# A change to a kernel

A Trainium2 kernel in Tile. Each change is traced through the code before it is run; then its result is given, and at the end why.

## The inputs

From the reference program:

~~~python
D_MODEL = 1024
BATCH = 1
SEQ = 1024
DEPTH = 2
DEC_BATCH = 1
DEC_SEQ = 32
PAST_LEN = 256
CHUNK = 64
N_A = DEPTH // 2
N_B = DEPTH - N_A
POOL_WINDOWS = (2, 4, 8, 16)
POOL_GROUP = D_MODEL // 8
POOL_WIDTH = 4 * POOL_GROUP
POOL_HIST = max(POOL_WINDOWS) - 1
N_DIFF_HEADS = 4
DIFF_HEAD_DIM = D_MODEL // 16
DIFF_V_DIM = 2 * DIFF_HEAD_DIM
DIFF_Q_WIDTH = N_DIFF_HEADS * 2 * DIFF_HEAD_DIM
DIFF_OUT_WIDTH = N_DIFF_HEADS * DIFF_V_DIM
N_MEM = 256
N_MEM_HEADS = 4
MEM_HEAD_DIM = D_MODEL // 8
MEM_WIDTH = N_MEM_HEADS * MEM_HEAD_DIM
MIX_IN = POOL_WIDTH + MEM_WIDTH
MIX_OUT = POOL_WIDTH + MEM_WIDTH
D_FF = 4 * D_MODEL
Q_BLOCK = 128
EPS = 1e-6
kernel_name = "yoco_pool_diffattn_streaming_step"
_drawn_inputs = setup_inputs
def setup_inputs(seed: int = 0) -> dict:
    key = jax.random.key(seed)
    ks = iter(jax.random.split(key, 32))
    f32 = jnp.float32
    nrm = lambda shape, s=1.0: jax.random.normal(next(ks), shape, f32) * s
    gain = lambda shape: 1.0 + 0.05 * jax.random.normal(next(ks), shape, f32)
    return {
        "x_prompt": nrm((BATCH, SEQ, D_MODEL)),
        "x_sample": nrm((DEC_BATCH, DEC_SEQ, D_MODEL)),
        "mem_prompt": nrm((BATCH, N_MEM, D_MODEL)),
        "cache_k": nrm((DEC_BATCH, PAST_LEN, N_DIFF_HEADS, DIFF_V_DIM)),
        "cache_v": nrm((DEC_BATCH, PAST_LEN, N_DIFF_HEADS, DIFF_V_DIM)),
        "cache_mem_k": nrm((DEPTH, DEC_BATCH, N_MEM, N_MEM_HEADS, MEM_HEAD_DIM)),
        "cache_mem_v": nrm((DEPTH, DEC_BATCH, N_MEM, N_MEM_HEADS, MEM_HEAD_DIM)),
        "state_pool": nrm((N_A, DEC_BATCH, POOL_HIST, POOL_WIDTH)),
        "g_attn": gain((DEPTH, D_MODEL)),
        "w_in": nrm((DEPTH, D_MODEL, MIX_IN), D_MODEL ** -0.5),
        "w_out": nrm((DEPTH, MIX_OUT, D_MODEL), MIX_OUT ** -0.5),
        "g_mem": gain((DEPTH, D_MODEL)),
        "w_mem_kv": nrm((DEPTH, D_MODEL, 2 * MEM_WIDTH), D_MODEL ** -0.5),
        "g_ffn": gain((DEPTH, D_MODEL)),
        "w_ff1": nrm((DEPTH, D_MODEL, D_FF), D_MODEL ** -0.5),
        "w_ff2": nrm((DEPTH, D_FF, D_MODEL), D_FF ** -0.5),
        "w_pool": nrm((N_A, 4, POOL_GROUP, POOL_GROUP), POOL_GROUP ** -0.5),
        "pool_scale": gain((N_A, POOL_WIDTH)),
        "lambda_qk": nrm((N_B, 4, DIFF_HEAD_DIM), 0.1),
        "g_subln": gain((N_B, DIFF_V_DIM)),
        "g_kv": gain((D_MODEL,)),
        "w_kv": nrm((D_MODEL, 2 * N_DIFF_HEADS * DIFF_V_DIM), D_MODEL ** -0.5),
        "g_final": gain((D_MODEL,)),
    }
def setup_inputs(seed=0):
    import zlib
    import numpy as np
    out = dict(_drawn_inputs(seed))
    spreads = {}
    factors = {'g_subln': 4.257}
    for name, (base, spread) in spreads.items():
        noise = np.random.default_rng([zlib.crc32(name.encode()), seed]).standard_normal(out[name].shape)
        drawn = base * np.exp(spread * noise) if base else spread * noise
        out[name] = __import__('jax').numpy.asarray(drawn.astype(out[name].dtype))
    for name, factor in factors.items():
        out[name] = (out[name] * factor).astype(out[name].dtype)
    return out
~~~

## The kernel

This version passes the check below. Parts that the changes do not touch are left out, as marked.

~~~python
import math
from contextlib import ExitStack
import numpy as np
import concourse.bass as bass
import concourse.tile as tile
from concourse import mybir
F32 = mybir.dt.float32
F32R = mybir.dt.float32r
AF = mybir.ActivationFunctionType
ALU = mybir.AluOpType
AX = mybir.AxisListType
D = 1024
SEQ = 1024
NS = 32
NT = SEQ + NS
GW = 352
# ... lines 17 to 19 left out
EPS = 1e-6
LAM_INIT = 0.8 - 0.6 * math.exp(-0.3)
SLOPES = [2.0 ** (-2 * (h + 1)) for h in range(4)]
SC_MEM = 128.0 ** -0.5
SC_DIFF = 64.0 ** -0.5
NB = 16
NW = 8
NRAW = 6
NWB = 14
# ... lines 29 to 34 stand in the diff
class Kern:
    def __init__(self, ctx, tc, t):
        self.ctx, self.tc, self.nc, self.t = ctx, tc, tc.nc, t
    def mm3(self, ps, ah, al, bh, bl, first, last, more=False):
        mm = self.nc.tensor.matmul
        mm(ps, lhsT=ah, rhs=bh, start=first, stop=False, skip_group_check=more)
        mm(ps, lhsT=ah, rhs=bl, start=False, stop=False, skip_group_check=more)
        self.last_mm = mm(ps, lhsT=al, rhs=bh, start=False, stop=last, skip_group_check=more)
    def split(self, hi, lo, src, lo_eng=None):
        self.nc.scalar.copy(hi, src)
        (lo_eng or self.nc.vector).tensor_tensor(lo, src, hi.bitcast(F32), ALU.subtract)
# ... lines 46 to 70 left out
    def raw_tile(self, src):
        raw = self.wpool.tile([128, 4, 128], F32, tag="wraw", name="wraw", bufs=NRAW)
        self.nc.sync.dma_start(raw.rearrange("p a b -> p (a b)"), src)
        return raw
    def weight_load(self):
        if self.wstop:
            return
        w = next(self.wlist, None)
        if w is None:
            self.wstop = True
# ... lines 81 to 89 stand in the diff
    def weight_split(self):
        nc = self.nc
        if not self.wraw:
            self.weight_load()
        if not self.wraw:
            return
        raws, gcol, eng = self.wraw.pop(0)
        if gcol is not None:
            for a, raw in enumerate(raws):
                g = self.gains[:, gcol + 4 * a:gcol + 4 * a + 4].unsqueeze(2).broadcast_to([128, 4, 128])
                nc.gpsimd.tensor_tensor(raw, raw, g, ALU.mult)
        self.wready.append([self.part(raw, eng) for raw in raws])
    def weight(self):
        while len(self.wready) < 1 + self.ahead:
            n = len(self.wready)
            self.weight_split()
            if len(self.wready) == n:
                break
        return self.wready.pop(0)
    def dense(self, ps, W, g, turn=False):
        steps = self.g_dense(ps, W, g)
        with self.tc.issue_after(self.last_mm.ins) if turn else ExitStack():
            next(steps)
        for _ in steps:
            pass
    def g_dense(self, ps, W, g, chunks=range(C)):
        for c in chunks:
            hi, lo = W[c // 4]
            self.mm3(ps, hi[:, c % 4, :], lo[:, c % 4, :], self.xh[g][:, c, :], self.xl[g][:, c, :],
# ... lines 119 to 122 left out
    def stile(self):
        return self.xtile() if self.xbanks else self.sctile()[:, :512]
    def xtile(self):
        return self.psum.tile([128, 512], F32, tag="xb", name="xb", bufs=4)
    def banks(self, xbanks):
# ... lines 128 to 131 left out
        self.psum_pool = self.tc.tile_pool(name=f"ps{self.n_pools}", bufs=1, space=bass.MemoryType.PSUM, reuse_waits="tile")
        self.psum = self.psum_pool.__enter__()
    def mmtile(self):
        return self.psum.tile([128, 512], F32, tag="mm", name="mm", bufs=2)
# ... lines 136 to 139 left out
    def alloc_x(self, g):
        h = self.xpool.tile([128, C, GW], F32R, tag=f"xh{g}", name=f"xh{g}")
        l = self.xpool.tile([128, C, GW], F32R, tag=f"xl{g}", name=f"xl{g}")
        self.xh[g], self.xl[g] = h, l
    def after(self, tiles, fn):
        self.pend.append([tiles, fn])
    def tick(self):
        due = [x for x in self.pend if x[0] <= 1]
        self.pend = [[n - 1, fn] for n, fn in self.pend if n > 1]
        for _, fn in due:
            fn()
    def sumsq_add(self, acc, x, first, pool, N=GW, tag="sq", eng=None):
        nc = self.nc
        if first:
# ... lines 154 to 157 left out
        (eng or nc.vector).tensor_tensor(acc, acc, sq, ALU.add)
    def rstd(self, acc, n, r, pool=None, tile=None, out=False):
# ... lines 160 to 162 left out
        acc = acc if isinstance(acc, list) else [acc]
        for i, part in enumerate(acc):
            nc.tensor.matmul(ps, lhsT=self.ones, rhs=part, start=i == 0, stop=i == len(acc) - 1)
        y = (pool or self.base).tile([128, N], F32, tag="rs_y", name="rs_y", bufs=1)
# ... lines 167 to 169 left out
        nc.vector.scalar_tensor_tensor(r, ps, n * EPS, r, ALU.add, ALU.mult)
        nc.vector.tensor_scalar(r, r, -0.5 / n, 1.5, ALU.mult, ALU.add)
        nc.vector.tensor_tensor(ps if out else r, r, y, ALU.mult)
        return ps
    def new_rs(self, g):
        self.rs[g] = self.xpool.tile([128, GW], F32, tag=f"rs{g}", name=f"rs{g}")
        return self.rs[g]
    def take(self, x, g, c, gcol=None, pool=(1, 3, 5)):
        h, lo = self.xh[g][:, c, :], self.xl[g][:, c, :]
        if gcol is None:
            self.split(h, lo, x, self.nc.gpsimd if c in pool else self.nc.vector)
            return
        gain = self.gains[:, gcol + c:gcol + c + 1]
        self.nc.scalar.mul(h, x, gain)
        self.nc.vector.scalar_tensor_tensor(lo, x, gain, h.bitcast(F32), ALU.mult, ALU.subtract)
    def setup(self):
        nc, t, ctx, tc = self.nc, self.t, self.ctx, self.tc
        self.done = set()
        self.pu, self.pend, self.last_exp, self.last_add = {}, [], None, None
        self.wlist, self.wraw, self.wready, self.ahead, self.wstop = self.weights(), [], [], 1, False
# ... lines 190 to 196 stand in the diff
        self.gains = b.tile([128, 69], F32, name="gains")
        self.ones = b.tile([128, 128], F32, name="ones")
        nc.vector.memset(self.ones, 1.0)
        self.epsc = b.tile([128, 1], F32, name="epsc")
        nc.vector.memset(self.epsc, EPS)
        self.kscr = [[self.dram.tile([128, 256], F32, name=f"kscr{l}{h}") for h in range(4)] for l in range(2)]
        self.vscr = [[self.dram.tile([128, 2, 128], F32, name=f"vscr{l}{h}") for h in range(4)] for l in range(2)]
        self.oscr = [[self.dram.tile([128, NT], F32, name=f"oscr{l}{c}") for c in range(8)] for l in range(2)]
        self.xscr = [self.dram.tile([128, C, GW], F32, name=f"xscr{g}") for g in range(NG)]
    def setup_late(self, b):
# ... lines 207 to 210 left out
        self.claim(b, (("os", 512, 2),))
# ... lines 212 to 224 left out
        nc.vector.tensor_reduce(sm, pr, AX.X, ALU.add)
# ... lines 226 to 228 left out
        nc.vector.tensor_scalar(self.lam, ex[:, 0:1], ex[:, 1:2], LAM_INIT, ALU.subtract, ALU.add)
# ... lines 230 to 234 left out
    def mem_rstd(self, p):
        self.mr = p.tile([128, 256], F32, tag="mr", name="mr")
        acc = p.tile([128, 256], F32, tag="mks", name="macc", bufs=2)
        for c in range(C):
            self.sumsq_add(acc, self.mx[:, c, :], c == 0, p, 256, "mvs", self.nc.gpsimd)
        self.rstd(acc, D, self.mr)
    def mem_gain(self, l, p):
        for _ in self.mem_gains(l, p):
            pass
# ... lines 244 to 257 left out
    def mem_kv(self, l, j, p):
        nc, t = self.nc, self.t
        W = self.weight()
        ps = self.dntile()[:, :256]
        for c in range(C):
            hi, lo = W[c // 4]
            self.mm3(ps, hi[:, c % 4, :], lo[:, c % 4, :], self.mh[:, c, :], self.ml[:, c, :], c == 0, c == C - 1)
# ... lines 265 to 273 left out
    def mem_v(self, l, j, s, p):
# ... lines 275 to 278 left out
        s2 = p.tile([128, 2, 128], F32, tag="mvs", name="mvs", bufs=2)
        nc.scalar.copy(s2.rearrange("p a b -> p (a b)"), pt)
        nc.sync.dma_start(t["mem_v"][l, j - 4], s2)
        nc.sync.dma_start(self.vscr[l][j - 4], s2)
    def mem_project(self, l, h, p, out, qs, gate=()):
        nc = self.nc
        W = self.weight()
# ... lines 286 to 288 left out
        for g in range(NG):
            ps = self.dntile()[:, :GW]
            yield from self.g_dense(ps, W, g)
            qf = p.tile([128, GW], F32, tag="qf", name="qf", bufs=2)
            nc.vector.tensor_tensor(qf, ps, self.rs[g], ALU.mult)
            for a, lo, hi in ((0, 0, 512), (1, 512, SEQ)):
                lo, hi = max(lo, g * GW), min(hi, (g + 1) * GW)
                if lo < hi:
                    s = slice(lo - 512 * a, hi - 512 * a)
                    self.split(q[a][:, 0, s], q[a][:, 1, s], qf[:, lo - g * GW:hi - g * GW], nc.gpsimd)
# ... lines 299 to 301 left out
    def mem_load_kv(self, l, h, p):
# ... lines 303 to 307 left out
        self.split(k[:, 0], k[:, 1], kr)
        vr = p.tile([128, 2, 128], F32, tag="mkr", name="mvr", bufs=1)
        nc.sync.dma_start(vr, self.vscr[l][h])
        self.split(v[:, 0], v[:, 1], vr)
        return k, v
    def mem_scores(self, p, kv, q, key):
# ... lines 314 to 326 left out
        self.done.add(key)
        yield 0.33
    def mem_values(self, l, h, half, p, kv, pr):
# ... lines 330 to 332 left out
        for a in range(2):
# ... lines 334 to 337 left out
            ph = p.tile([128, 512], F32R, tag="aTh", name="aTh", bufs=2)
            pl = p.tile([128, 512], F32R, tag="aTl", name="aTl", bufs=2)
            self.split(ph, pl, pt)
            parts.append((ph, pl))
            yield 0.6
        po = self.mmtile()
        for a in range(2):
            self.mm3(po, v[:, 0, a], v[:, 1, a], parts[a][0], parts[a][1], a == 0, a == 1)
            yield 0.65
        if h < 3:
            o = p.tile([128, 512], F32, tag="os", name="mo", bufs=2)
            nc.scalar.copy(o, po)
            nc.sync.dma_start(self.oscr[l][4 + h][:, 512 * half:512 * half + 512], o)
            self.done.add(("o", l, h, half))
            return
        for g in range(NG):
            a, b = max(512 * half, g * GW), min(512 * half + 512, (g + 1) * GW)
            if a < b:
                s = slice(a - g * GW, b - g * GW)
                self.split(self.xh[g][:, C - 1, s], self.xl[g][:, C - 1, s], po[:, a - 512 * half:b - 512 * half])
    def mem_sample(self, l, p, qs):
# ... lines 359 to 365 left out
        self.done.add(("m", l, "s"))
# ... lines 367 to 375 left out
        nc.scalar.copy(aT, pt)
        yield from self.wait(2)
        po = self.mmtile()[:, :128]
        for h in range(4):
            for a in range(2):
                b = 128 * a + NS * h
                nc.tensor.matmul(po[:, NS * h:NS * h + NS], lhsT=vc[:, h, a, :], rhs=aT[:, b:b + NS],
                                 start=a == 0, stop=a == 1)
        o = p.tile([128, 4, NS], F32, tag="os", name="oss", bufs=2)
        nc.scalar.copy(o.rearrange("p a b -> p (a b)"), po)
# ... lines 386 to 388 left out
        self.split(self.xh[2][:, C - 1, s], self.xl[2][:, C - 1, s], o[:, 3, :])
        self.done.add(("o", l, "s"))
        yield 0.6
    def mem_unit(self, l, p, fill, qq, sample):
        for h in range(4):
# ... lines 394 to 397 left out
            if h == 3:
                self.need(fill, self.done, ("x", l))
# ... lines 400 to 404 left out
    def until(self, key):
        while key not in self.done:
            yield None
    def wait(self, w):
        while w > 0:
            yield 1.0
            w -= 1.0
    def drive(self, units, fill, ratio):
        self.queue, self.side, self.round = [], [], 0
        for unit in units:
            while self.step(unit, fill, ratio):
                pass
        idle = iter(())
        while self.queue or self.side:
            self.step(idle, fill, ratio)
    def step(self, unit, fill, ratio):
        w = next(unit, None)
        alive = w is not None
        owed = w or 0.0
        while self.queue and self.queue[0][0] <= self.round:
            t = next(self.queue[0][1], None)
            if t is None:
                self.queue.pop(0)
# ... lines 428 to 430 left out
        for x in list(self.side):
            t = next(x, None)
# ... lines 433 to 438 left out
        while owed > 0:
            t = next(fill, -1.0)
# ... lines 441 to 444 left out
    def weave(self, main, other):
        for i, w in enumerate(main):
# ... lines 447 to 449 left out
        for _ in other:
# ... lines 451 to 457 left out
        while k not in where:
            t = next(fill, 0.0)
            assert t is not None or k in where
    def softmax(self, p, sc, P, n, W, scale, tag="pA3"):
# ... lines 462 to 489 left out
    def pool_project(self, g, p):
        W = self.weight()
# ... lines 492 to 495 left out
    def pool_diff(self, g, p, U, out):
# ... lines 497 to 503 left out
        for k in range(g + 1):
            lo, sh = (2 << k) - 1, 1 << k
# ... lines 506 to 521 left out
        for lo, hi in ((0, 512), (512, SEQ)):
# ... lines 523 to 537 left out
    def mix0(self, U, mp):
        nc, t = self.nc, self.t
        with self.tc.tile_pool(name="att0", bufs=1, reuse_waits="tile") as p:
# ... lines 541 to 553 left out
    def claim(self, p, tags):
        for tag, n, bufs in tags:
            p.tile([128, n], F32, tag=tag, name=tag, bufs=bufs)
# ... lines 557 to 586 left out
    def diff_project(self, h, p, out, smp):
        nc, t = self.nc, self.t
        W = self.weight()
# ... lines 590 to 595 left out
        W = self.weight()
# ... lines 597 to 604 left out
        W = self.weight()
        Q = []
        for g in range(NG):
# ... lines 608 to 611 left out
            lo, end = g * GW, min((g + 1) * GW, SEQ)
            if h:
                yield from self.until(("s", h - 1, (end - 1) // 256))
            while lo < end:
                n = lo // 256
                hi = min(end, 256 * (n + 1))
# ... lines 618 to 621 left out
                for c in range(2):
                    b = slice(64 * c, 64 * c + 64)
                    self.split(q[b, c, 0, s], q[b, c, 1, s], qf[b, lo - g * GW:hi - g * GW], nc.gpsimd)
                lo = hi
                if hi == 256 * (n + 1):
# ... lines 627 to 633 left out
    def diff_keys(self, h, d, p, smp):
# ... lines 635 to 638 left out
        for a in range(4):
            s = slice(256 * a, 256 * a + 256)
            nc.scalar.copy(KS[0:64, 0, s], kst[0:64, s])
            nc.scalar.copy(KS[64:128, 1, s], kst[64:128, s])
# ... lines 643 to 646 left out
    def diff_vals(self, h, d, p, smp):
# ... lines 648 to 651 left out
        for b in range(2):
# ... lines 653 to 656 left out
            self.split(V[:, 0, 4 * b:4 * b + 4, :].rearrange("p a b -> p (a b)"),
# ... lines 658 to 661 left out
        nc.scalar.copy(smp["v"][:, h, :], pt[:NS, :128])
        self.done.add(("v", h))
        yield 0.3
    def combine(self, p, P, W, p0, p1, r0, lr1):
        nc = self.nc
        nc.scalar.mul(p1[:P, :W], p1[:P, :W], lr1)
        nc.vector.scalar_tensor_tensor(p0[:P, :W], p0[:P, :W], r0, p1[:P, :W], ALU.mult, ALU.subtract)
    def diff_scores(self, h, pair, p, d, A):
# ... lines 670 to 673 left out
        for i in (2 * pair, 2 * pair + 1):
# ... lines 675 to 678 left out
            for c in range(2):
# ... lines 680 to 691 left out
                if c:
                    pr = p.tile([128, Wk], F32, tag="p1", name="pr", bufs=1)
# ... lines 694 to 705 left out
            A.append(prs[0])
            if i % 2:
                self.done.add(("s", h, pair))
            yield 0.33 * (pair + 1)
    def diff_values(self, h, pair, p, d, A):
# ... lines 711 to 713 left out
        po = None
        for kk in range(0, nk + 2, 2):
            if kk:
                if po is None:
                    po = self.mmtile()[:, :256]
                for a in range(2):
                    k = kk - 2 + a
                    self.mm3(po, V[:, 0, k, :], V[:, 1, k, :], ah[:, 256 * a:256 * a + 256],
                             al[:, 256 * a:256 * a + 256], k == 0, k == nk - 1)
            if kk < nk:
                pt = self.mmtile()
                for a in range(2):
                    for i in range(2):
                        k = 128 * (kk + a)
                        nc.tensor.transpose(pt[:, 256 * a + 128 * i:256 * a + 128 * i + 128], A[i][:, k:k + 128],
# ... lines 729 to 731 left out
                self.split(ah, al, pt)
                yield 0.9
        of = p.tile([128, 256], F32, tag="of", name="of", bufs=2)
        nc.scalar.copy(of, po)
# ... lines 736 to 748 left out
    def diff_sample(self, p, smp):
# ... lines 750 to 764 left out
        nc.vector.tensor_tensor(sb.rearrange("p (a b) -> p a b", a=2),
                                sc.rearrange("p (a b) -> p a b", a=2)[:, :, :288],
                                self.dists.unsqueeze(1).broadcast_to([128, 2, 288]), ALU.add)
# ... lines 768 to 776 left out
        nc.scalar.copy(aT[:, :256], pt[:, :256])
        nc.scalar.copy(aT[:NS, 256:], pt[:NS, 256:384])
        yield from self.wait(2)
        po = self.mmtile()[:, :128]
        for h in range(4):
            o = po[:, NS * h:NS * h + NS]
# ... lines 783 to 787 left out
        of = p.tile([128, 128], F32, tag="of", name="ofs", bufs=2)
        nc.scalar.copy(of, po)
# ... lines 790 to 794 left out
    def diff_unit(self, p, fill, dd, smp):
        for h in range(4):
# ... lines 797 to 802 left out
            for pair in range(4):
                A = []
                yield from self.backlog(2)
                yield from self.diff_scores(h, pair, p, d, A)
                self.later(3, self.diff_values(h, pair, p, d, A))
        self.side.append(self.diff_sample(p, smp))
    def mix1(self):
        self.nq, self.nmk = 4, 1
        with self.tc.tile_pool(name="attd", bufs=1, reuse_waits="tile") as self.pd, \
                self.tc.tile_pool(name="att1", bufs=1, reuse_waits="tile") as p:
            dd, qq = {}, {}
            self.qp = p
            self.claim(self.pd, (("kst", NT, 1), ("vst", NT, 1), ("ks", 2 * SEQ, 1), ("v", 2 * SEQ, 1), ("pA2", 768, 2),
                                 ("std", 8, 4), ("pad", 672, 1)))
            self.claim(p, (("q", 1024, self.nq), ("qf", GW, 2), ("st", 16, 4), ("pA3", 1024, 2), ("aTh", 512, 2),
                           ("aTl", 512, 2), ("mkr", 256, 1), ("mk", 512, 1), ("pad", 128, 1)))
            self.setup_late(p)
            self.claim(p, (("mv", 512, 1), ("p1", 1024, 1), ("rs_y", 256, 1), ("rs_r", 256, 1), ("sq", 256, 1),
# ... lines 821 to 836 left out
    def new_x(self, l):
        for g in range(NG):
            self.alloc_x(g)
        self.done.add(("x", l))
    def open_tiles(self, l):
        W = self.W = {}
        self.open = []
        for c in range(C - 1):
# ... lines 845 to 848 left out
            if c < 3:
                W[c] = self.weight()
        places = [(0, 0), (0, 1), (0, 2), (1, 0), (1, 1), (1, 2)]
        for n, (g, j) in enumerate(places):
# ... lines 853 to 857 left out
            yield from self.g_dense(ps, W[j], g, range(C - 1))
    def head(self, l, c):
        for g in range(NG):
            o = self.wpool.tile([128, 512], F32, tag="wraw", name="o", bufs=NRAW)[:, :GW]
            self.nc.sync.dma_start(o, self.oscr[l][c][:, g * GW:(g + 1) * GW])
            self.take(o, g, c, pool=())
    def tail(self, l):
        nc, t = self.nc, self.t
        xin = t["xT"] if l == 0 else self.xscr
        with self.tc.tile_pool(name=f"s{l}", bufs=1, reuse_waits="tile") as sp, \
                self.tc.tile_pool(name=f"ff{l}", bufs=1, reuse_waits="tile") as p:
            self.claim(sp, tuple((f"s{g}", C * GW, 1) for g in range(NG)))
            x = [p.tile([128, C, GW], F32, name=f"x{g}") for g in range(NG)]
            acc = [self.sum_tile(p, g) for g in range(NG)]
            self.claim(p, (("sq", GW, 2),))
            for g in range(NG):
# ... lines 874 to 885 stand in the diff
    def bank(self):
        self.turn += 1
        return (self.mmtile, self.mmtile, self.dntile, self.dntile)[self.turn % 4]()[:, :GW]
    def project(self, l, sp, p, po, x, acc):
        nc = self.nc
        self.turn = -1
# ... lines 892 to 898 stand in the diff
                pass
            added(g, j, ps)
# ... lines 901 to 908 stand in the diff
                self.dense(ps, W[j], g, True)
                added(g, j, ps)
# ... lines 911 to 929 stand in the diff
        return out
    def operand(self, name, pool, tag):
        self.X[name] = pool.tile([128, 2, 4, GW], F32R, tag=tag, name=name)
    def put(self, name, s, src, pool=False):
        self.split(self.X[name][:, 0, s, :], self.X[name][:, 1, s, :], src[:, s, :], self.nc.gpsimd if pool else None)
    def normed(self, l, g, x, half, po):
        out = po.tile([128, 4, GW], F32, tag="xf", name="xf", bufs=4)
        for c in range(0, 4, 2):
            for i in (c, c + 1):
                self.norm(l, g, x, 4 * half + i, out[:, i, :])
            yield out, slice(c, c + 2)
    def operands0(self, l, sp, po, x, acc):
        self.rs[0] = self.rstd(acc, D, self.new_rs(0), out=True)
        self.X, self.x0 = {}, []
        for half, name in enumerate(("B11", "B21")):
            self.operand(name, sp, f"s{half}")
            for out, s in self.normed(l, 0, x, half, po):
# ... lines 947 to 985 stand in the diff
            at = STEPS * (b + 1) + LAG
            self.plan_weights("r", b, at, (-14, -12, -5, -4), (2, 4, 11, 10), (
                ("A11", -7), ("A12", -4), ("S2", 9), ("S3", 13), ("S1", 14), ("S4", 17), ("A21", 24), ("A22", 26)))
# ... lines 989 to 1002 stand in the diff
                self.pos()
                if self.at > STEPS + LAG:
                    next(second, None)
        for _ in second:
            pass
# ... lines 1008 to 1014 stand in the diff
    def job(self, at, fn):
        self.jobs.append((at, fn))
    def pos(self):
        self.at += 1
        while self.jobs and self.jobs[0][0] <= self.at:
            self.jobs.pop(0)[1]()
    def block(self, kind, b, k):
        u, i = (k % 2, k // 2) if kind == "a" else (k // 2, k % 2)
        src = self.t["w_ff1" if kind == "a" else "w_ff2"][32 * self.l + 2 * b + i]
        self.raws[kind, b, k] = self.raw_tile(src[:, 512 * u:512 * u + 512])
    def plan_weights(self, kind, b, at, loads, sums, parts):
        nc = self.nc
        S = {}
        def raw(k):
            return self.raws[kind, b, k]
        def add(k):
            S[k] = S[2] if k == 4 else self.ph.tile([128, 4, 128], F32, tag="ws", name="ws", bufs=3)
            x, y, op = ((2, 3, ALU.add), (1, 0, ALU.subtract), (0, 2, ALU.subtract), (1, 2, ALU.subtract))[k - 1]
            x = S[1] if k == 2 else raw(x)
            y = S[2] if k == 4 else raw(y)
            nc.vector.tensor_tensor(S[k], x, y, op)
# ... lines 1036 to 1047 stand in the diff
            self.job(at + o, lambda k=k: add(k + 1))
        for k, o in parts:
            self.job(at + o, lambda k=k: part(k))
    def low(self, kind, k):
        return self.nc.vector
    def role(self, k, b=0):
# ... lines 1054 to 1060 stand in the diff
        h = h or self.role(k, b)
        self.nc.scalar.activation(h, src, AF.Relu)
        self.nc.scalar.activation(h, h, AF.Square)
        self.H[b][k] = h
    def steps(self, ps, b, a, x, first=True, last=True, more=False):
        hi, lo = self.A["a", b, a]
        for c in range(4):
            if isinstance(x, int):
                bh, bl = self.xh[2][:, 4 * x + c, :], self.xl[2][:, 4 * x + c, :]
            else:
                bh, bl = self.X[x][:, 0, c, :], self.X[x][:, 1, c, :]
            self.mm3(ps, hi[:, c, :], lo[:, c, :], bh, bl, first and c == 0, last and c == 3, more)
            yield
    def onto(self, ps, b, a, x):
        yield from self.steps(ps, b, a, x, first=False, more=True)
    def plain(self, ps, b, i):
        for n in (0, 1) if i == 1 else (1, 0):
            yield from self.steps(ps, b, f"A{i}{n + 1}", n, n == i - 1, n != i - 1)
        self.hidden(b, f"G{i}", ps)
    def copy(self, k, ps):
        out = self.role(k)
# ... lines 1082 to 1088 stand in the diff
        u, z = self.D[b % 2], self.D[1 - b % 2]
        self.H[b] = {}
        yield from self.steps(u, b, "A11", "B11")
        p1 = self.copy("p1", u)
        yield from self.plain(z, b, 1)
        yield from self.onto(u, b, "S2", "T2")
        u2 = self.copy("u2", u)
        yield from self.steps(z, b, "A12", "B21")
        self.sum_of(b, "B11", p1, z)
        yield from self.onto(u, b, "S3", "T3")
        u3 = self.copy("u3", u)
        yield from self.steps(z, b, "S1", "T1")
        self.sum_of(b, "B22", u3, z)
        yield from self.onto(u, b, "A22", "T4")
        self.hidden(b, "B21", u)
        yield from self.onto(z, b, "S4", "B22")
# ... lines 1105 to 1137 stand in the diff
        self.H[b][k, "p"] = hi, lo
    def plan_hidden(self, b, at):
        def sub(out, a, c):
            h = self.H[b]
            h[out] = self.role(out)
            self.nc.gpsimd.tensor_tensor(h[out], h[a], h[c], ALU.subtract)
        for k, o in (("B11", -7), ("G1", -3), ("G2", -2), ("B22", 4), ("B21", 5), ("T2", 9), ("T1", 13), ("T3", 14),
                     ("T4", 33)):
            self.job(at + o, lambda k=k: self.hidden_part(b, k))
        for o, out, a, c in ((-27, "T1", "B12", "B11"), (-25, "T2", "B22", "T1"), (-23, "T3", "B22", "B12"),
                             (2, "T4", "B21", "T2")):
            self.job(at + o, lambda out=out, a=a, c=c: sub(out, a, c))
    def ff2_pair(self, b, x):
        nc = self.nc
        H = self.H[b]
        X = [self.xtile()[:, :GW] for _ in range(4)]
        def add(g, j, u, ps):
            xj = x[g][:, j + 4 * u, :]
            nc.vector.tensor_tensor(xj, xj, ps, ALU.add)
        def product(ps, a, k, j, first=True, last=True, more=False):
            hi, lo = self.A["r", b, a]
            self.mm3(ps, hi[:, j, :], lo[:, j, :], *H[k, "p"], first, last, more)
        def chain(a, k, j, g, u, first=False):
            product(X[j], a, k, j, first, True, not first)
            yield
            add(g, j, u, X[j])
        def plain(u, a1, a2, j):
            ps = self.mmtile()[:, :GW]
            product(ps, a1, "G1", j, True, False)
            yield
            product(ps, a2, "G2", j, False, True)
            yield
            add(2, j, u, ps)
        for j in range(4):
            yield from chain("A11", "B11", j, 0, 0, True)
        for j in range(4):
            yield from plain(0, "A11", "A12", j)
        for j in range(4):
            ps = self.mmtile()[:, :GW]
            product(ps, "A12", "B21", j)
            yield
            add(0, j, 0, ps)
        for j in range(4):
            yield from chain("S2", "T2", j, 1, 0)
        Y = {}
        for n, j in ((1, 0), (0, 0), (1, 1), (0, 1), (2, 0), (0, 2), (2, 1), (1, 2), (0, 3), (1, 3), (2, 2), (2, 3)):
            if n == 0:
                yield from chain("S3", "T3", j, 1, 1)
                continue
            if n == 1:
                Y[j] = self.mmtile()[:, :GW]
                product(Y[j], "S1", "T1", j)
            else:
                product(Y[j], "S4", "B22", j, False, True, True)
            yield
            add(1, j, 2 - n, Y[j])
        for j in range(4):
            yield from plain(1, "A21", "A22", j)
        for j in range(4):
            yield from chain("A22", "T4", j, 0, 1)
    def plan_last(self, sp):
        place = []
        def late(k):
            n = len(place) % 4
            t = sp.tile([128, 4, 2, GW], F32R, tag=f"s{len(place) // 4}", name="h2") if n == 0 else place[-1]
            place.append(t)
            self.hidden_part(NB - 1, k, t[:, n])
        at = STEPS * (NB - 1)
        for k, o in (("B11", 12), ("B22", 14), ("B21", 16), ("B12", 18), ("G1", 19), ("G2", 20)):
            self.job(at + o, lambda k=k: self.hidden_part(NWB, k))
        for k, o in (("G1", 15), ("B11", 22), ("B22", 30), ("B21", 34), ("B12", 39), ("G2", 46)):
            self.job(at + o, lambda k=k: late(k))
        n = 0
        for u in range(2):
            for b in range(NWB, NB):
                for i in range(2):
                    self.job(at + 18 + 2 * n, lambda b=b, k=2 * u + i: self.block("r", b, k))
                    self.job(at + 28 + 2 * n, lambda b=b, k=2 * u + i: self.row(b, k))
                    n += 1
    def row(self, b, k):
        self.A["r", b, k] = self.part(self.raws["r", b, k], self.low("r", k))
    def ff2_last(self, l, p, x):
        nc = self.nc
        acc = [self.sum_tile(p, g) for g in range(NG)]
        rows = [(b, i) for b in range(NWB, NB) for i in range(2)]
        for g in ORDER:
            if l == 0:
                self.alloc_x(g)
            for j in range(8):
                ps = (self.dntile if j % 2 else self.mmtile)()[:, :GW]
                for n, (b, i) in enumerate(rows):
                    k = f"G{i + 1}" if g == 2 else f"B{i + 1}{g + 1}"
                    hi, lo = self.A["r", b, 2 * (j // 4) + i]
                    self.mm3(ps, hi[:, j % 4, :], lo[:, j % 4, :], *self.H[b][k, "p"], n == 0, n == len(rows) - 1)
                self.tick()
                xj = x[g][:, j, :]
                nc.vector.tensor_tensor(xj, xj, ps, ALU.add)
                if l and g == ORDER[-1] and j == 7:
                    sq = p.tile([128, GW], F32, tag="sq", name="sq", bufs=2)
                    nc.scalar.activation(sq, xj, AF.Square)
                    acc[g] = [acc[g], sq]
                else:
                    self.sumsq_add(acc[g], xj, j == 0, p)
                if l == 0:
                    self.take(xj, g, j, pool=())
                else:
                    k = GFIN + j
                    nc.scalar.mul(xj, xj, self.gains[:, k:k + 1])
            if l == 0:
                nc.sync.dma_start(self.xscr[g], x[g])
            if l == 0 or g != ORDER[-1]:
                self.after(2 if g == ORDER[-1] else 4, lambda g=g: self.finish(l, g, p, x[g], acc[g]))
            else:
                self.finish(l, g, p, x[g], acc[g])
            if g == ORDER[0]:
                self.weight_split()
                self.weight_load()
    def finish(self, l, g, p, x, acc):
        nc = self.nc
        r = self.new_rs(g)
        self.rstd(acc, D, r)
# ... lines 1259 to 1263 left out
    def x_dma(self, g, xg, first=0):
        nc, t = self.nc, self.t
        for a in range(first, 4):
            nc.sync.dma_start(xg[:, 2 * a:2 * a + 2], t["xT"][g, :, 2 * a:2 * a + 2])
    def x_sums(self, g, xg, p):
        acc = p.tile([128, GW], F32, tag="acc", name=f"acc{g}", bufs=3)
        for c in range(C):
            self.sumsq_add(acc, xg[:, c, :], c == 0, p)
        return acc
    def warm(self, p, n):
# ... lines 1274 to 1276 left out
        for _ in range(n):
            self.nc.tensor.matmul(ps, lhsT=w[:, :128], rhs=w, start=True, stop=True)
    def start(self, U):
        nc, t, tc = self.nc, self.t, self.tc
        with tc.tile_pool(name="pre", bufs=1, reuse_waits="tile") as pre:
            x = [pre.tile([128, C, GW], F32, name=f"x{g}") for g in reversed(range(NG))][::-1]
            W = [[], []]
            raws = []
            src = next(self.wlist)[0]
            for a in range(2):
                raw = self.wpool.tile([128, 4, 128], F32, tag="wraw", name="wraw", bufs=NRAW)
                nc.scalar.dma_start(raw.rearrange("p a b -> p (a b)"), src[:, 512 * a:512 * a + 512])
                raws.append(raw)
# ... lines 1290 to 1299 left out
            self.ident = self.base.tile([128, 128], F32, name="ident")
# ... lines 1301 to 1303 left out
            for a in range(2):
                W[0].append(self.part(raws[a], nc.vector))
# ... lines 1306 to 1308 left out
            W[1] = self.wready.pop(0)
            banks = [[self.dntile(), self.mmtile()] for _ in range(2)]
            sc = self.sctile()
            banks.append([sc[:, :512], sc[:, 512:]])
            acc = []
            for g in range(NG):
# ... lines 1315 to 1318 left out
                for k in range(2):
                    for _ in self.g_dense(banks[g][k][:, :GW], W[k], g):
                        pass
                    if g == NG - 1:
                        self.factors(acc, k, banks, U)
                acc.append(self.x_sums(g, x[g], pre))
            self.factors(acc, 2, banks, U)
    def factors(self, acc, g, banks, U):
        with self.tc.issue_after(self.last_mm.ins):
            self.rstd(acc[g], D, self.new_rs(g))
        for k in range(2):
            self.pool_take(banks[g][k], U[k], g)
    def run(self):
# ... lines 1332 to 1334 left out
        self.banks(False)
        with self.tc.tile_pool(name="mem", bufs=1, reuse_waits="tile") as mp:
            self.claim(mp, (("wph", 512, 1), ("wpl", 512, 1), ("memx", 2048, 1), ("mh", 2048, 1), ("ml", 2048, 1),
                            ("mr", 256, 1), ("mks", 256, 2), ("mvs", 256, 2)))
            with self.tc.tile_pool(name="mq0", bufs=1, reuse_waits="tile") as self.qp:
# ... lines 1340 to 1343 left out
        self.banks(False)
# ... lines 1345 to 1366 left out
def kernel(**inputs):
# ... lines 1368 to 1380 left out
    arr["w_ff2"] = a["w_ff2"].reshape(64, 128, D)
# ... lines 1382 to 1411 left out
~~~

## The check

Each version is built for the chip and then run in the instruction-level simulator with its race detector on. The run must end, and the outputs must be finite and agree with the reference within bounds. A version can fail by a data race, a semaphore race, a deadlock, NaN or inf, wrong values, a read of memory that it has not written, or a refusal by the build. The simulator fills memory that was never written with NaN and refuses most reads of bytes that still belong to an earlier tile. Tile gives a tile its slot at its first write; tiles of one tag take their slots in the order in which the code first writes them, while other ready work may be reordered; a deadlock over slots is found when the kernel is built. The race detector takes semaphore waits and drains, with what follows from them, as order. Queue order serves between TensorE's matmuls and transposes, except in the row-tile case below; on another engine it does not order a compute instruction's write after an earlier compute instruction's read, whatever the distance. It also counts as data races, when nothing orders them, two engines on one PSUM bank and 32-partition quadrant, reads included; two matmuls from different row tiles of one tiling mode into one bank and quadrant; and two Pool instructions in which different Q7 cores both read or both write the same 16 partitions, the cores being counted from each operand's start partition. A wait on an engine's compute instruction covers its earlier compute instructions. Most reads of SBUF or PSUM bytes last written under another tensor's name are refused, padding included.

## Change 1, to the kernel above

~~~diff
--- before.py
+++ after.py
@@ -29,6 +29,7 @@
 WARM = 9
 STEPS = 44
 LAG = 22
+T2_AT, T_AT = 4, 16
 ORDER = (2, 0, 1)
 YOFF = 896
 GA, GM, GF, GKV, GFIN, PSC, GSUB = 0, 16, 32, 48, 56, 64, 68
@@ -81,9 +82,11 @@
         else:
             self.wraw.append(([self.raw_tile(w[0][:, 512 * a:512 * a + 512]) for a in range(2)],) + w[1:])
     def part(self, src, eng):
-        pool, n = self.wdest
-        hi = pool.tile([128, 4, 128], F32R, tag="whi", name="whi", bufs=n)
-        lo = pool.tile([128, 4, 128], F32R, tag="wlo", name="wlo", bufs=n)
+        if self.wplace:
+            hi, lo = self.wplace.pop(0), self.wplace.pop(0)
+        else:
+            hi = self.wpool.tile([128, 4, 128], F32R, tag="whi", name="whi", bufs=NW)
+            lo = self.wpool.tile([128, 4, 128], F32R, tag="wlo", name="wlo", bufs=NW)
         self.nc.scalar.copy(hi, src)
         eng.tensor_tensor(lo, src, hi.bitcast(F32), ALU.subtract)
         return hi, lo
@@ -190,7 +193,7 @@
         self.base = ctx.enter_context(tc.tile_pool(name="base", bufs=1))
         self.dram = ctx.enter_context(tc.tile_pool(name="dram", bufs=1, space=bass.MemoryType.DRAM))
         self.wpool = ctx.enter_context(tc.tile_pool(name="wpool", bufs=1))
-        self.wdest = self.wpool, NW
+        self.wplace = None
         self.xpool = ctx.enter_context(tc.tile_pool(name="xpool", bufs=1))
         self.xh, self.xl, self.rs = [None] * NG, [None] * NG, [None] * NG
         b = self.base
@@ -874,12 +877,16 @@
                 nc.sync.dma_start(x[g][:, 0:3], xin[g][:, 0:3])
             for g in range(NG):
                 nc.sync.dma_start(x[g][:, 3:8], xin[g][:, 3:8])
-            with self.tc.tile_pool(name=f"out{l}", bufs=1, reuse_waits="tile") as po:
-                self.claim(po, (("whi", 512, 2), ("wlo", 512, 2), ("xf", 4 * GW, 4)))
-                self.project(l, sp, p, po, x, acc)
-            with self.tc.tile_pool(name=f"h2{l}", bufs=1, reuse_waits="tile") as ph:
-                self.claim(ph, (("ws", 512, 3),) + tuple((k, GW, 1) for k in ("b11", "b12", "b21", "b22", "g1")))
-                self.ff(l, sp, p, ph, x, acc)
+            with self.tc.tile_pool(name=f"h1{l}", bufs=1, reuse_waits="tile") as ph:
+                self.claim(ph, (("ws", 512, 3),) + tuple((k, GW, 1) for k in ("b12", "b21", "b22")))
+                self.l, self.p, self.ph = l, p, ph
+                self.raws, self.A, self.H = {}, {}, {}
+                with self.tc.tile_pool(name=f"out{l}", bufs=1, reuse_waits="tile") as po:
+                    self.claim(po, (("xf", 4 * GW, 4),))
+                    self.project(l, sp, p, po, x, acc)
+                    self.ff_first(l, sp, po, x, acc)
+                with self.tc.tile_pool(name=f"h2{l}", bufs=1, reuse_waits="tile") as self.ph2:
+                    self.ff(l, sp, x)
     def sum_tile(self, p, g):
         pool = p if g < 2 else self.xpool
         return pool.tile([128, GW], F32, tag=f"acc{g}", name=f"acc{g}")
@@ -892,7 +899,7 @@
         def added(g, j, ps):
             nc.vector.tensor_tensor(x[g][:, j, :], x[g][:, j, :], ps, ALU.add)
             self.sumsq_add(acc[g], x[g][:, j, :], j == first[g], p, eng=nc.gpsimd if g < 1 else None)
-        first = (0, 0, 3)
+        first = (0, 0, 7)
         W = self.W
         for g, j, ps in self.open:
             for _ in self.g_dense(ps, W[j], g, range(C - 1, C)):
@@ -901,8 +908,11 @@
         self.banks(True)
         self.ahead = 0
         for j in range(3, 8):
-            self.wdest = (po, 2) if j == 7 else (self.wpool, NW)
+            if j == 7:
+                w = sp.tile([128, 4, 4, 128], F32R, tag="s2", name="w7")
+                self.wplace = [w[:, i] for i in range(4)]
             W[j] = self.weight()
+        self.wplace = None
         for g in range(2):
             for j in range(3, 8):
                 ps = self.bank()
@@ -911,19 +921,23 @@
             if g == 0:
                 self.after(1, lambda: self.operands0(l, sp, po, x[0], acc[0]))
         more = self.operands1(l, sp, p, po, x[1], acc[1])
-        for n, j in enumerate((3, 4, 5, 6, 7, 0, 1, 2)):
+        for n, j in enumerate((7, 3, 4, 5, 6, 0, 1, 2)):
             ps = self.bank()
             self.dense(ps, W[j], 2, True)
             added(2, j, ps)
-            if n < 3:
-                self.wdest = self.wpool, NW
-                W[n] = self.weight()
-            if n:
-                next(more, None)
-        for _ in more:
-            pass
+            if 0 < n < 4:
+                W[n - 1] = self.weight()
+            next(more, None)
+            if n == 3:
+                for k in range(4):
+                    self.block("a", 0, k)
+            if n > 3:
+                self.row0(n - 4)
+        self.more = more
         self.ahead = 1
         self.weight_load()
+    def row0(self, k):
+        self.A["a", 0, ("A11", "A12", "A21", "A22")[k]] = self.part(self.raws["a", 0, k], self.nc.vector)
     def norm(self, l, g, x, c, out):
         k = GF + 8 * l + c
         self.nc.vector.scalar_tensor_tensor(out, x[:, c, :], self.gains[:, k:k + 1], self.rs[g], ALU.mult, ALU.mult)
@@ -947,39 +961,39 @@
                 self.put(name, s, out)
             self.x0.append(out)
     def operands1(self, l, sp, p, po, x, acc):
-        def sub(out, a, b):
+        def sub(name, tag, out, a, b):
+            self.operand(name, self.xpool, tag)
             for s in (slice(0, 2), slice(2, 4)):
                 self.nc.vector.tensor_tensor(out[:, s], a[:, s], b[:, s], ALU.subtract)
-                yield s
+                self.put(name, s, out)
+                yield
         b11, b21 = self.x0
         self.rs[1] = self.rstd(acc, D, self.new_rs(1), out=True)
+        yield
         self.operand("B22", sp, "s2")
-        for name, tag in (("T1", "xh0"), ("T2", "xl0"), ("T3", "xh1"), ("T4", "xl1")):
-            self.operand(name, self.xpool, tag)
         for b22, s in self.normed(l, 1, x, 1, po):
             self.put("B22", s, b22)
         yield
+        self.operand("B12", self.xpool, "xl1")
         for b12, s in self.normed(l, 1, x, 0, po):
-            pass
-        for name, out, a, b in (("T1", b11, b12, b11), ("T3", b12, b22, b12), ("T2", b22, b22, b11),
-                                ("T4", b21, b21, b22)):
-            yield
-            for s in sub(out, a, b):
-                self.put(name, s, out)
-    def operands2(self, l, ph, x, acc):
+            self.put("B12", s, b12)
+        yield
+        yield from sub("T1", "xh0", b11, b12, b11)
+        yield
+        yield from sub("T3", "xh1", b12, b22, b12)
+        yield from sub("T2", "xl0", b22, b22, b11)
+        yield from sub("T4", "xl1", b21, b21, b22)
+    def operands2(self, l, x, acc):
         self.rs[2] = self.rstd(acc, D, self.new_rs(2), out=True)
         yield
         self.alloc_x(2)
         for c in range(C):
-            xg = self.norm(l, 2, x, c, ph.tile([128, GW], F32, tag="h2h", name="xf", bufs=5))
-            self.split(self.xh[2][:, c, :], self.xl[2][:, c, :], xg, self.nc.gpsimd if c % 2 else None)
+            xg = self.norm(l, 2, x, c, self.xtile()[:, :GW])
+            self.split(self.xh[2][:, c, :], self.xl[2][:, c, :], xg)
             yield
-    def ff(self, l, sp, p, ph, x, acc):
-        self.l, self.p, self.ph = l, p, ph
-        self.at, self.jobs = 0, []
-        self.wdest = self.wpool, NW
-        self.raws, self.A, self.H = {}, {}, {}
-        for b in range(NB):
+    def ff_first(self, l, sp, po, x, acc):
+        self.at, self.jobs = -4, []
+        for b in range(1, NB):
             self.plan_weights("a", b, STEPS * b, (-14, -12, -9, -8), (-3, -1, 9, 10), (
                 ("A11", -7), ("A12", 0), ("S2", 5), ("S3", 12), ("S1", 16), ("A22", 20), ("A21", 23), ("S4", 24)))
         for b in range(NWB):
@@ -989,14 +1003,17 @@
             self.plan_hidden(b, at)
         self.plan_last(sp)
         self.jobs.sort(key=lambda x: x[0])
-        while self.jobs[0][0] < 0:
-            self.jobs.pop(0)[1]()
         self.D = [self.dntile()[:, :GW] for _ in range(2)]
-        third = self.operands2(l, ph, x[2], acc[2])
+        third = self.operands2(l, x[2], acc[2])
         for _ in self.ff1_first():
             self.pos()
-            if self.at > 4:
+            if self.at > T2_AT:
                 next(third, None)
+            if self.at > T_AT:
+                next(self.more, None)
+        for _ in self.more:
+            pass
+    def ff(self, l, sp, x):
         second = self.second(x)
         for b in range(1, NB):
             for _ in self.ff1(b):
@@ -1008,7 +1025,7 @@
         while self.jobs:
             self.jobs.pop(0)[1]()
         self.wstop = False
-        self.ff2_last(l, p, x)
+        self.ff2_last(l, self.p, x)
     def second(self, x):
         for b in range(NWB):
             yield from self.ff2_pair(b, x)
@@ -1036,12 +1053,6 @@
         def part(k):
             src = S[int(k[1])] if k[0] == "S" else raw(("A11", "A12", "A21", "A22").index(k))
             self.A[kind, b, k] = self.part(src, self.low(kind, k))
-        if kind == "a" and b == 0:
-            for k in range(4):
-                self.job(-20, lambda k=k: self.block(kind, b, k))
-            for k in ("A11", "A12", 1, 2, "S1", "S2", 3, 4, "S4", "S3", "A22", "A21"):
-                self.job(-10, lambda k=k: add(k) if isinstance(k, int) else part(k))
-            return
         for k, o in enumerate(loads):
             self.job(at + o, lambda k=k: self.block(kind, b, k))
         for k, o in enumerate(sums):
@@ -1054,7 +1065,8 @@
         pool, tag, bufs = {"p1": (self.xpool, "rs0", 1), "u2": (self.xpool, "rs1", 1), "G2": (self.xpool, "rs2", 1),
                            "T4": (self.xpool, "acc2", 1), "u3": (self.p, "acc0", 1), "T1": (self.p, "acc1", 1),
                            "T2": (self.p, "sq", 2), "T3": (self.p, "sq", 2),
-                           "G1": (self.ph, "g1", 1) if b % 2 else (self.base, "rs_y", 1)}.get(
+                           "B11": (self.ph2, "b11", 1) if b else (self.p, "acc0", 1),
+                           "G1": (self.ph2, "g1", 1) if b % 2 else (self.base, "rs_y", 1)}.get(
             k, (self.ph, k.lower(), 1))
         return pool.tile([128, GW], F32, tag=tag, name=k.lower(), bufs=bufs)
     def hidden(self, b, k, src, h=None):
@@ -1082,7 +1094,7 @@
         self.nc.scalar.copy(out, ps)
         return out
     def sum_of(self, b, k, x, ps):
-        h = self.role(k)
+        h = self.role(k, b)
         self.nc.vector.tensor_tensor(h, x, ps, ALU.add)
         self.hidden(b, k, h, h)
     def ff1(self, b):
@@ -1105,33 +1117,20 @@
         self.sum_of(b, "B12", u2, z)
         yield from self.plain(u, b, 2)
     def ff1_first(self):
-        u, z = self.D
         m = [self.mmtile()[:, :GW] for _ in range(2)]
         self.H[0] = {}
-        yield from self.steps(u, 0, "A11", "B11")
-        p1 = self.copy("p1", u)
-        yield from self.steps(m[0], 0, "A12", "B21")
-        self.sum_of(0, "B11", p1, m[0])
-        yield from self.steps(z, 0, "S1", "T1")
-        yield from self.onto(u, 0, "S2", "T2")
-        u2 = self.copy("u2", u)
-        yield from self.steps(m[1], 0, "S4", "B22")
-        b12 = self.role("B12")
-        self.nc.vector.tensor_tensor(b12, u2, m[1], ALU.add)
-        yield from self.onto(u, 0, "S3", "T3")
-        u3 = self.copy("u3", u)
-        self.nc.vector.tensor_tensor(b12, b12, z, ALU.add)
-        self.hidden(0, "B12", b12, b12)
-        self.sum_of(0, "B22", u3, z)
-        yield from self.onto(u, 0, "A22", "T4")
-        self.hidden(0, "B21", u)
-        yield from self.plain(z, 0, 1)
-        yield from self.plain(u, 0, 2)
+        for g, banks in enumerate((m, self.D)):
+            for i in range(2):
+                for n in range(2):
+                    yield from self.steps(banks[i], 0, f"A{i + 1}{n + 1}", f"B{n + 1}{g + 1}", n == 0, n == 1)
+                self.hidden(0, f"B{i + 1}{g + 1}", banks[i])
+        for i in range(2):
+            yield from self.plain(m[i], 0, i + 1)
     def hidden_part(self, b, k, place=None):
         if place is None:
             t = ("h2", 5) if k[0] != "G" else (k.lower(), 1)
-            hi = self.ph.tile([128, GW], F32R, tag=t[0] + "h", name="h2h", bufs=t[1])
-            lo = self.ph.tile([128, GW], F32R, tag=t[0] + "l", name="h2l", bufs=t[1])
+            hi = self.ph2.tile([128, GW], F32R, tag=t[0] + "h", name="h2h", bufs=t[1])
+            lo = self.ph2.tile([128, GW], F32R, tag=t[0] + "l", name="h2l", bufs=t[1])
         else:
             hi, lo = place[:, 0], place[:, 1]
         self.split(hi, lo, self.H[b][k], self.nc.gpsimd)
~~~

### Trace

1. Hunks in order.
 - Constants `T2_AT, T_AT = 4, 16` are added.
 - `part` takes places from `wplace`, else `wpool` with `NW`=8.
 - `setup` sets `wplace = None`.
 - `tail` opens `h1` (ws, b12, b21, b22) around `out` (xf only), then `h2` after `out` closes.
 - `project` sets `first` to (0, 0, 7) and puts W[7] in sp tag s2. Group 2 runs j = 7,3,4,5,6,0,1,2, with blocks and `row0` inside.
 - `operands1` adds B12 in xl1 and creates T1..T4 each just before its subtraction. `operands2` writes xf into `xtile` banks.
 - `ff_first` starts at -4. The special job list for block 0 goes.
 - `role` moves B11, `sum_of` passes b, `ff1_first` is plain products, and `hidden_part` uses `ph2`.

2. W[7]. The tile [128,4,4,128] has 2048 words a partition, against 8·352=2816 claimed for s2. Could an earlier weight take these places? The printed `weight` with `ahead=0` splits only when `wready` is empty, and any leftover is consumed at j=3. At j=7 two raws pop four places: hi, lo, hi, lo, each fully written by `part`. The last readers are the group 2 matmuls at n=0. The next s2 tile, B22, is written at n=1, after them in the code.

3. Weight slots. W[3..6] hold 2 each, so all 8 hi slots. At n=1 W[3] is finished and W[0] takes its two; n=2 and n=3 do the same with W[4] and W[5]. At n=4 W[6] is finished and `row0(0)` takes one; n=5 takes the other, and n=6 and n=7 take W[0]'s two, read at n=5. Raws: `weight` for W[2] uses two of six at n=3 and splits them, then four blocks follow, consumed by `row0`. The order closes without a cycle.

4. `operands1` by trips. n=0: rs[1]. n=1: B22. n=2: B12. n=3 and 4: T1 halves. n=5: pause. n=6 and 7: T3 halves. Four halves (T2, T4) remain. The arithmetic keeps its order: b11 = b12-b11, b12 = b22-b12, b22 = b22-b11, b21 = b21-b22. B12 is put before b12 is overwritten. xf needs four tiles (two in x0, b22, b12), which equals bufs=4.

5. `ff1_first` yields. 8 calls of `steps` by 4 is 32, and two `plain` calls give 16: 48 in all. From -4 this ends at 44 = STEPS, where block 1 expects to start. The first job is a block 1 load at 44-14=30. So the removed loop over negative jobs has nothing left to run.

6. Does T4 overwrite B12? `more` resumes at at=17 (yield 21): T2 at 17 and 18, T4's first put at 19 (yield 23). But `A21·B12` is at yields 25 to 28, later in the code, and both tiles have tag xl1 with one slot. T4 takes its slot at its first write, so it needs B12's release, which includes those later matmuls. Is that a cycle? Those matmuls need A21 (from `row0(2)`), B12's halves and D[1], all already made, and nothing of T4. Scalar or vector may stall at T4's put, but the preceding work on the PE needs neither. Scalar and vector results that come later (the hidden B12 and B22) feed no matmul up to yield 28: `D[1]` is a separate bank. PE can therefore finish B12 and free the slot. T4 is first read in `ff1(1)`. No cycle remains, only a stall.

7. `operands2`. rs[2] comes at at=5, the eight chunks at 6 to 13; the `plain` reads of xh[2] begin at yield 33 (at=29). Each xf is written to PSUM by vector in fp32, which the Trainium skill allows. Its tensor inputs are x in SBUF and rs[2]; if rs[2] is in PSUM it is the only PSUM tensor input, so the rule that a second one reads as zeros is not hit. The split now takes scalar and vector, never gpsimd, so no Pool access to PSUM. With xb at 4 slots, one possibly held by rs[2] leaves three that are freed as each split ends. The lines placing rstd's `ps` are left out. Tiles live at the same time lie in separate banks, a reused slot waits for its earlier tile's last use, and accesses within one tile are chained by data, which closes the bank question.

8. PSUM in `ff1_first`. m[0], m[1] are mm, D the two dn. m[0] is restarted by `plain` at yield 33, after `hidden` reads it at yield 9; Tile tracks that write after read. Each group of two `steps` has start on the first and stop on the last, and no other group opens in that bank.

9. `role`. B11 of block 0 goes to p's acc0, after acc[0] was consumed by rs[0]. Its readers are the T1 subtraction at 39 and `hidden_part` at 66-7=59. The next acc0 tile, u3 of block 1, comes after 24 yields, near 68. Later B11 goes to ph2's b11. The conditional expressions touch `ph2` only for b nonzero or odd, so during `ff_first` it is not evaluated. `hidden_part` first runs at 59, after `ph2` opens. The subtractions at 39, 41 and 43 find B11, B12, B22, the last made at about 29.

10. G1 for block 0 goes to base rs_y at about at=37, after rs[2]'s rstd at 5; G2 to rs2 likewise. acc[2] is initialised at j=7, now the first of group 2: `first = (0, 0, 7)`.

11. Space. `out` is 16·1408 = 22528 bytes. `h2` is h2h 5, h2l 5, four G halves, b11 and g1: 16·1408 = 22528. h1 is 6144+4224 = 10368. The sum is 32896, the same as the previous ph (6144 + 19·1408 = 32896). No growth.

12. Values. B11 = A11·B11 + A12·B21 on group 0, B12 = A11·B12 + A12·B22 on group 1, and G1, G2 on group 2: the same quantities the Strassen form makes. `row0`'s index order equals `raw`'s.

13. Weighing. No fault was found. The riskiest access is T4's put into B12's slot ahead of B12's last matmuls; `A21` comes from `row0(2)` and owes nothing to T4, which closes it. Left-out lines of rstd and any unseen use of `wdest` remain open. The forecast is a pass.

Verdict before the run: it passes the check (chance of passing: 77 in 100).

### Result

The version passed the check.

## Why change 1 passed

A near version deadlocked:

~~~text
DeadlockException: Deadlock detected!
Tile u3_4018 (needed by I-4019, InstTensorCopy from kernel.py::1095) is waiting for a slot of tag 'acc0' of pool 'ff0' (bufs=1); all of that tag's slots are held by b11_3979.
Tile wraw_4558 (needed by I-4559, InstDMACopy from kernel.py::74) is waiting for a slot of tag 'wraw' (without tag= or offset=, a tile's tag is its name) of pool 'wpool' (bufs=6); all of that tag's slots are held by wraw_4125, wraw_4143, wraw_4314, wraw_4334, wraw_4410, wraw_4420.
[cut]
~~~

From that version to this one:

~~~diff
--- before.py
+++ after.py
@@ -980,8 +980,7 @@
         yield
         yield from sub("T1", "xh0", b11, b12, b11)
-        self.done.add(("T1", l))
         yield
+        yield from sub("T3", "xh1", b12, b22, b12)
         yield from sub("T2", "xl0", b22, b22, b11)
-        yield from sub("T3", "xh1", b12, b22, b12)
         yield from sub("T4", "xl1", b21, b21, b22)
     def operands2(self, l, x, acc):
@@ -1096,5 +1095,5 @@
         return out
     def sum_of(self, b, k, x, ps):
-        h = self.role(k)
+        h = self.role(k, b)
         self.nc.vector.tensor_tensor(h, x, ps, ALU.add)
         self.hidden(b, k, h, h)
@@ -1121,5 +1120,5 @@
         m = [self.mmtile()[:, :GW] for _ in range(2)]
         self.H[0] = {}
-        for g, banks in enumerate((self.D, m)):
+        for g, banks in enumerate((m, self.D)):
             for i in range(2):
                 for n in range(2):
@@ -1127,5 +1126,5 @@
                 self.hidden(0, f"B{i + 1}{g + 1}", banks[i])
         for i in range(2):
-            yield from self.plain(self.D[i], 0, i + 1)
+            yield from self.plain(m[i], 0, i + 1)
     def hidden_part(self, b, k, place=None):
         if place is None:
~~~

The riskiest place is tag `acc0` of `self.p`, which has one slot. `role` now gives it to block 0's B11, and `u3` of every block after that takes it too. Block 0 is safe: B11's last reader is `hidden_part` at 66 - 7 = 59, ahead of block 1's `u3`, written after 24 yields, at 44 + 24 = 68.

From block 1 on, B11 must go elsewhere, and `h = self.role(k, b)` in `sum_of` sends it to `b11` of `ph2`. The near version had `h = self.role(k)`, whose default `b=0` picks `acc0`. Its message says so: `u3_4018` waits for a slot of tag `acc0` held by `b11_3979`.

The code closes the cycle. Block 1's `T1` subtraction (110 - 27 = 83) and `hidden_part` (103) read B11, and that subtraction needs B12. B12 reads `z` after `onto(z, b, "S4", "B22")`, which must follow `sum_of(b, "B22", u3, z)` reading `z`, and that needs `u3`. The `wraw` line of the message is likely a consequence.

The deciding rule, one slot freed only after its readers, comes from the code and the message. The kernel before the change was protected because B11 had its own tag `b11` for every `b`. The build found the deadlock, so no program reached a chip.

The trace in hindsight. The forecast was right. Step 9 decided it: readers of block 0's B11 end at 59, `u3` of block 1 comes near 68, and "Later B11 goes to ph2's b11". It did not say that this rests on `sum_of` passing `b`, which step 1 had listed. Recounted and standing: 48 yields, the first job at 30, T4's first put at yield 23 against reads at 25 to 28, and 32896 bytes on both sides. The pass settles, for the checker, the stall in step 6 and the doubt about unseen uses of `wdest`. Step 7 rested partly on left-out lines of `rstd`; the pass clears that bank count for the checker only.

To carry over. When a role's slot is made to depend on a block index with a default, check that every caller passes the index. Then compare the last reader of each tile in a one-slot tag with the next first write.
